# A change to a kernel

A Trainium2 kernel in raw Bass. Each change is traced through the code before it is run; then its result is given, and at the end why.

## The inputs

From the reference program:

~~~python
D_MODEL = 1024
BATCH = 1
SEQ = 256
DEPTH = 1
HEAD_DIM = 64
N_MOBA_HEADS = 6
N_DIFF_HEADS = 6
N_SB_HEADS = 6
DIFF_QK_DIM = HEAD_DIM // 2
MOBA_BLOCK = 256
MOBA_TOPK = 3
MOBA_Q_CHUNK = 64
Q_BLOCK = 128
D_FF = 2816
N_BRANCH = 3
LN_EPS = 1e-5
SUBLN_EPS = 1e-5
MOBA_W = N_MOBA_HEADS * HEAD_DIM
DIFF_QK_W = N_DIFF_HEADS * 2 * DIFF_QK_DIM
DIFF_V_W = N_DIFF_HEADS * HEAD_DIM
SB_W = N_SB_HEADS * HEAD_DIM
IN_SIZES = (MOBA_W, MOBA_W, MOBA_W, DIFF_QK_W, DIFF_QK_W, DIFF_V_W, SB_W, SB_W, SB_W, N_BRANCH * D_MODEL)
N_IN = 3 * MOBA_W + 2 * DIFF_QK_W + DIFF_V_W + 3 * SB_W + N_BRANCH * D_MODEL
F32 = jnp.float32
DEPTH_2 = 2
N_A_LAYERS = DEPTH_2 // 2
N_B_LAYERS = DEPTH_2 - N_A_LAYERS
CONV_WIDTH = 3
N_HEADS = 16
HEAD_DIM_2 = D_MODEL // N_HEADS
N_KV_GROUPS = 4
HEADS_PER_GROUP = N_HEADS // N_KV_GROUPS
CMP_BLOCK = 32
CMP_STRIDE = 16
CMP_HIDDEN = 4 * HEAD_DIM_2
SEL_BLOCK = 64
N_SELECT = 16
WINDOW = 512
N_KV_SLOTS = 6
QUERY_CHUNK = 32
EPS = 1e-6
def setup_inputs(seed=0):
    out = dict(first_inputs(seed))
    for name, value in second_inputs(seed + 1).items():
        if name != "x":
            out[name + "_2"] = value
    return out
def setup_inputs(seed=0):
    import zlib
    import numpy as np
    out = dict(_drawn_inputs(seed))
    spreads = {}
    factors = {'b_gate': 8.0,
     'diff_lambda': 3.325,
     'diff_subln_g': 8.0,
     'ffn_norm_2': 3.505,
     'kv_norm_2': 8.0,
     'cmp_pos_2': 2.876,
     'cmp_b1_2': 41.066,
     'k_norm_2': 8.0,
     'q_norm_2': 8.0}
    for name, (base, spread) in spreads.items():
        noise = np.random.default_rng([zlib.crc32(name.encode()), seed]).standard_normal(out[name].shape)
        drawn = base * np.exp(spread * noise) if base else spread * noise
        out[name] = __import__('jax').numpy.asarray(drawn.astype(out[name].dtype))
    for name, factor in factors.items():
        out[name] = (out[name] * factor).astype(out[name].dtype)
    return out
~~~

## The kernel

This version passes the check below. Parts that the changes do not touch are left out, as marked.

~~~python
from contextlib import ExitStack
import concourse.bass as bass
from concourse import mybir
F32 = mybir.dt.float32
F32R = mybir.dt.float32r
BF16 = mybir.dt.bfloat16
ALU = mybir.AluOpType
ACT = mybir.ActivationFunctionType
AX = mybir.AxisListType
P = 128
D = 1024
KC = D // P
S = 256
NT = S // P
# ... lines 15 to 21 left out
HD = 64
# ... lines 23 to 30 left out
DIFF_SCALE = 32.0 ** -0.5
MASKED = -1e30
N_CMP = 15
GROUPS = 4
PER_GROUP = 4
# ... lines 36 to 38 left out
CONV_W, POS, CMP_B, Q_NORM, K_NORM, SUBLN, ROWS = 0, 24, 56, 60, 61, 64, 65
# ... lines 40 to 45 left out
def two_block_kernel(nc, t, out):
# ... lines 47 to 50 left out
    with ExitStack() as ctx:
        def sb(name, shape, dt=F32):
            return ctx.enter_context(nc.sbuf_tensor(name, shape, dt))
        def sem(name):
            return ctx.enter_context(nc.semaphore(name))
# ... lines 56 to 62 left out
        z_sb = sb("z_sb", [P, NT, D])
        xT = sb("xT", [P, KC, 2, S], F32R)
        xT_hi, xT_lo = xT[:, :, 0, :], xT[:, :, 1, :]
# ... lines 66 to 75 left out
        ident = sb("ident", [P, P])
        ident_b = sb("ident_b", [P, P], BF16)
        cols = sb("cols", [P, 80])
        bank = [ctx.enter_context(nc.psum_tensor(f"bank{i}", [P, 512], F32)) for i in range(8)]
        Y = [[bank[2], bank[3]], [bank[6], bank[7]]]
# ... lines 81 to 100 left out
        k_cmp = sb("k_cmp", [P, 2, 2 * 16])
        key_n = sb("key_n", [P, 2, NT, S])
        kc_n = sb("kc_n", [GROUPS * 16, 2 * HD])
        v_cmp = sb("v_cmp", [P, GROUPS, PER_GROUP * HD])
        xc_hi, xc_lo, hid_row, cmp_w2, hid, hid_v, key_sq, key_ms, cmp_bias, kc_sq, kc_ms = layer_memory([
            ("xc_hi", [P, 2, XC], F32R), ("xc_lo", [P, 2, XC], F32R),
            ("hid_row", [CMP_ROWS, 2, CMP_HID], F32),
            ("cmp_w2", [P, 2, 2, HD], F32), ("hid", [P, 2, 2, GROUPS * 16], F32),
            ("hid_v", [P, 2, GROUPS, PER_GROUP, 32], F32),
            ("key_sq", [P, 2, NT, S], F32), ("key_ms", [P, 2, 2, NT * GROUPS], F32),
            ("cmp_bias", [P, 2, 2], F32), ("kc_sq", [GROUPS * 16, HD], F32),
            ("kc_ms", [GROUPS * 16, 4], F32)])
        NQ = D // HD
        wg, wg_hi, wg_lo, branch_gate, q_ms, qT, sel_p, sel_pT, cmp_p, cmp_pT, cmp_mask, cmp_valid, cmp_row, sel_max, sel_sum, \
            sel_coef, sel_add = layer_memory([
                ("wg", [P, KC, 3 * NQ], F32), ("wg_hi", [P, KC, 3 * NQ], F32R), ("wg_lo", [P, KC, 3 * NQ], F32R),
                ("branch_gate", [P, NT, 3 * NQ], F32), ("q_ms", [P, 2, 2, NQ], F32),
                ("qT", [P, 2, PER_GROUP, S], F32),
                ("sel_p", [P, 2, 3, 512], F32), ("sel_pT", [P, 2, 3, 512], F32),
                ("cmp_p", [P, NT, NQ, 32], F32), ("cmp_pT", [P, NT, GROUPS, P], F32),
                ("cmp_mask", [P, NT, 16], F32), ("cmp_valid", [P, NT, 16], F32), ("cmp_row", [P, 2, NT, NQ], F32),
# ... lines 122 to 127 stand in the diff
            ("hT_hi", [P, FC, S], F32R), ("hT_lo", [P, FC, S], F32R),
            ("silu", [P, NT, 256], F32), ("h", [P, NT, 256], F32)])
        conv_v, conv_a, conv_c, conv_y, _, yT_hi, yT_lo, conv_b = layer_memory([
            ("conv_v", [P, KC, S + 2], F32), ("conv_a", [P, KC, S], F32), ("conv_c", [P, 2, 512], F32),
            ("conv_y", [P, 2, 512], F32), ("y_pad", [P, 16], F32), ("yT_hi", [P, KC, S], F32R), ("yT_lo", [P, KC, S], F32R),
# ... lines 133 to 194 left out
        keyT_psum = sem("keyT_psum")
        keys_ready = sem("keys_ready")
        values_ready = sem("values_ready")
        loaded_wg = sem("loaded_wg")
        wg_high = sem("wg_high")
# ... lines 200 to 206 stand in the diff
        q_rstd = sem("q_rstd")
        q_normed = sem("q_normed")
        qT_psum = sem("qT_psum")
        qT_ready = sem("qT_ready")
        cmp_masks = sem("cmp_masks")
        cmp_scored = sem("cmp_scored")
        cmp_shifted = sem("cmp_shifted")
        cmp_exped = sem("cmp_exped")
        cmp_weighted = sem("cmp_weighted")
# ... lines 216 to 222 stand in the diff
        sel_weighed = sem("sel_weighed")
        selT_psum = sem("selT_psum")
        selT_act = sem("selT_act")
        selT_dve = sem("selT_dve")
        sel_out = sem("sel_out")
        attended = sem("attended")
# ... lines 229 to 282 left out
        def normed_at(n, tt, which=None):
# ... lines 284 to 288 left out
        MOBA, DIFF, STICK = range(3)
# ... lines 290 to 322 left out
        UNITS = 2 * GROUPS
        Q_IN = [[0, 1], [6, 7]]
        Q_T = [[1, 2], [6, 7]]
        SCORES = [[3, 4, 5], [0, 1, 2]]
        CMP_OUT = [6, 7]
# ... lines 328 to 345 left out
        def _(sp):
# ... lines 347 to 377 left out
            for n, kind in enumerate(phases):
                s0 = first_slab[n]
                if kind == FFN:
# ... lines 381 to 391 left out
                    if n == 0:
                        for at, src in ((CONV_W, t["conv_w_2"][0].rearrange("w (k p) -> (w k) p", p=P)),
                                        (POS, t["cmp_pos_2"].rearrange("a (c q) d -> (a c) (q d)", q=2)),
                                        (CMP_B, t["cmp_b1_2"].rearrange("a (b p) -> (a b) p", p=P))):
                            sp.dma_start(z_sb[at:at + src.shape[0], 0, 0:P], src).then_inc(loaded_rows, 16)
                        for at, src in ((Q_NORM, t["q_norm_2"]), (K_NORM, t["k_norm_2"]), (SUBLN, t["diff_subln_g"])):
                            for twice in range(2):
                                sp.dma_start(z_sb[at:at + src.shape[0], 0, twice * HD:(twice + 1) * HD], src).then_inc(loaded_rows, 16)
                        sp.dma_start(z_sb[:, 1, 0:P], t["diff_lambda"][0].rearrange("a d -> (a d)").partition_broadcast(P)).then_inc(loaded_lam, 16)
# ... lines 401 to 480 left out
            def step(ins):
                made[0] += 1
                ins.then_inc(pool_step, 1)
                pool.wait_ge(pool_step, made[0])
# ... lines 485 to 538 left out
        def _(act):
# ... lines 540 to 574 left out
            for n, kind in enumerate(phases):
                s0 = first_slab[n]
                if kind == MIXER:
                    def tile_out(tile):
                        what = TILES[tile]
                        if what[0] in QKV:
                            _, blocks, first = QKV[what[0]]
                            act.wait_ge(slab_used, s0 + MIX_SLABS.index((tile, 1)) + 1)
                            for i in range(blocks // 2):
# ... lines 584 to 588 left out
                                nc.scalar.activation(qk[:, at:first + 2 * i + 2, :], src, ACT.Copy,
                                                     scale=HD ** -0.5 if queries else 1.0).then_inc(pair_read[tile % 2], 1)
# ... lines 591 to 601 left out
                    def logs_of(u):
# ... lines 603 to 607 left out
                        nc.scalar.activation(p, p, ACT.Exp, scale=-1.0).then_inc(logs, 1)
                        act.wait_ge(logs, k + 2)
                        nc.scalar.activation(p, p, ACT.Ln, bias=1.0).then_inc(logs, 1)
                    def weights_of(u):
                        b = u // HEADS
                        if b == STICK:
                            p = prob[:, u % 2, :]
                            act.wait_ge(score_read, u + 1)
                            nc.scalar.activation(p, p, ACT.Exp).then_inc(prob_ready, 1)
                            return
                        scale = HD ** -0.5 if b == MOBA else DIFF_SCALE
# ... lines 619 to 627 left out
                    def transposed(u):
# ... lines 629 to 631 left out
                        nc.scalar.activation(probT[:, u % 2, :], bank[6][:, 0:BW], ACT.Copy).then_inc(probT_ready, 1)
                    def pair_out(p, src):
# ... lines 634 to 636 left out
                        nc.scalar.activation(oT_hi[:, p % BC, :], src, ACT.Copy).then_inc(oT_high, 1)
                    def pair_begins(p):
# ... lines 639 to 644 left out
                        nc.scalar.activation(o_f, bank[7][:, 0:S], ACT.Copy).then_inc(o_copied, 1)
                        act.wait_ge(o_copied, k + 1)
                        nc.scalar.activation(ms_d, o_f, ACT.Square).then_inc(o_square, 1)
                    def pair_roots(p):
# ... lines 649 to 652 left out
                        nc.scalar.activation(o_root, o_root, ACT.Exp, scale=-0.5).then_inc(o_rstd, 1)
# ... lines 654 to 687 left out
                if kind == CONV:
                    split_to(s0 + 4)
                    for half in range(2):
                        act.wait_ge(slab_used, s0 + 2 * half + 2)
# ... lines 692 to 695 left out
                    for j in range(4):
# ... lines 697 to 701 left out
                        nc.scalar.activation(conv_c[:, j % 2, :], bank[4 * (j % 2)][:], ACT.Copy).then_inc(conv_c_ready, 1)
                        split_to(k + 1 + LEAD)
                        act.wait_ge(conv_y_ready, j + 1)
                        nc.scalar.activation(yT_hi[:, 2 * j:2 * j + 2, :], conv_y[:, j % 2, :].rearrange("p (k m) -> p k m", k=2),
                                             ACT.Copy).then_inc(yT_high, 1)
                    boundary(n)
                if kind == KV:
                    split_to(s0 + 4)
                    act.wait_ge(xc_zero, 1)
                    nc.scalar.activation(tokens_of(xc_hi)[:, :, GROUPS, 0:32:2], cols[:, POS:POS + 32].rearrange("p (a c) -> p a c", a=2),
                                         ACT.Copy).then_inc(xc_high, 1)
# ... lines 713 to 715 left out
                    def keys_out(slot, used):
# ... lines 717 to 720 left out
                        for tt in range(NT):
                            nc.scalar.activation(v[:, tt, :], bank[2 * slot + tt][:, S:2 * S], ACT.Copy).then_inc(values_ready, 1)
# ... lines 723 to 725 left out
                    for kv in range(2):
                        for gp in range(2):
                            src = bank[4 + kv][HD * gp:HD * (gp + 1), :].rearrange("p (b m) -> p b m", b=2)
                            for on in range(2):
                                nc.scalar.activation(tokens_of(xc_hi)[HD * on:HD * (on + 1), kv, gp:GROUPS:2, 0:S - on], src[:, :, on:S],
                                                     ACT.Copy).then_inc(xc_high, 1)
# ... lines 732 to 735 left out
                    def hidden_out(kv):
                        act.wait_ge(slab_used, s0 + 8 + 2 * kv)
                        nc.scalar.activation(hid_row[:, kv, :], bank[6 + kv][0:CMP_ROWS, 0:CMP_HID], ACT.Copy).then_inc(hid_rows, 1)
# ... lines 739 to 752 left out
                    nc.scalar.activation(kc_sq[:], bank[6][0:GROUPS * 16, 0:HD], ACT.Square, accum_out=kc_ms[:, 0:1]).then_inc(kc_squared, 1)
                if kind == NSA:
                    act.wait_ge(loaded_wg, 16)
                    nc.scalar.activation(wg_hi[:], wg[:], ACT.Copy).then_inc(wg_high, 1)
                    def squares(j, tt):
# ... lines 758 to 761 left out
                        nc.scalar.activation(z_sb[:, tt, 512 * j:512 * (j + 1)], bank[Q_IN[j][tt]][:], ACT.Square).then_inc(q_squared, 1)
# ... lines 763 to 769 left out
                    def exponentials(w):
                        act.wait_ge(sel_neg, w + 1)
                        if w >= 2:
                            act.wait_ge(selT_psum, w - 1)
                            act.wait_ge(sel_weighed, w - 1)
                        for tt in range(NT):
                            for r in range(PER_GROUP):
                                b, at = score_place(tt, r)
                                ins = nc.scalar.activation(sel_p[:, w % 2, b, at], bank[SCORES[w % 2][b]][:, at], ACT.Exp,
                                                           bias=sel_max[:, w % 2, tt * PER_GROUP + r:tt * PER_GROUP + r + 1],
                                                           accum_out=sel_sum[:, w % 2, tt, r:r + 1])
                        ins.then_inc(sel_exped, 1)
                    def transposed_weights(w):
                        act.wait_ge(selT_psum, w + 1)
                        if w >= 2:
                            act.wait_ge(sel_out, w - 1)
                        for b in range(2):
# ... lines 787 to 798 stand in the diff
                    for tt in range(NT):
# ... lines 800 to 815 stand in the diff
                if kind == FFN:
                    f = ffn_number[n]
                    def hidden(j):
                        act.wait_ge(hT_psum, token_before[n] + j + 1)
                        nc.scalar.activation(hT_hi[:, 2 * j:2 * j + 2, :],
                                             hidden_bank(n, j)[:].rearrange("p (c m) -> p c m", c=2),
                                             ACT.Copy).then_inc(hT_high, 1)
                    def feature_tile(j):
# ... lines 824 to 827 left out
                        for fb in range(2):
                            nc.scalar.activation(silu[:, fb, :], FEATURES[j % 2][fb][:, S:2 * S], ACT.Copy).then_inc(low_half, 1)
                        act.wait_ge(hT_ready, before)
                        for fb in range(2):
                            nc.scalar.activation(h[:, fb, :], FEATURES[j % 2][2 + fb][:, S:2 * S], ACT.Copy).then_inc(low_half, 1)
# ... lines 833 to 836 left out
                        nc.scalar.activation(hT_hi[:, 2 * j:2 * j + 2, :], h[:], ACT.Copy).then_inc(hT_high, 1)
# ... lines 838 to 853 left out
                    if n == 0:
                        act.wait_ge(lam_dots, 1)
                        nc.scalar.activation(lam_col[:, 2:4], lam_col[:, 0:2], ACT.Exp).then_inc(lam_exp, 1)
# ... lines 857 to 863 left out
        def _(dve):
            steps = [0]
            def step(ins):
                steps[0] += 1
                ins.then_inc(dve_step, 1)
                dve.wait_ge(dve_step, steps[0])
# ... lines 870 to 903 left out
            def layer_norm(n, tt, factor):
# ... lines 905 to 909 left out
                nc.vector.tensor_scalar(stats[:, 4 * tt + 2:4 * tt + 3], stats[:, 4 * tt + 1:4 * tt + 2], LN_EPS / factor ** 2, None,
                                        ALU.add).then_inc(spread, 1)
            def layer_norm_apply(n, tt):
# ... lines 913 to 918 left out
                nc.vector.scalar_tensor_tensor(out=xt, in0=xt, scalar=rstd, in1=gain[:, 1, :],
                                               op0=ALU.mult, op1=ALU.add).then_inc(normed, 1)
            def rms_norm(n, tt):
                dve.wait_ge(squared, NT * rms_uses[n] + tt + 1)
                nc.vector.tensor_scalar(stats[:, 10 + 2 * tt:11 + 2 * tt], stats[:, 8 + tt:9 + tt], 1.0 / D, RMS_EPS,
                                        ALU.mult, ALU.add).then_inc(spread, 1)
# ... lines 925 to 945 left out
            def small_columns():
                dve.wait_ge(cols_psum, 1)
                nc.vector.tensor_copy(cols[:, 0:ROWS], bank[7][:, 0:ROWS]).then_inc(cols_ready, 1)
                dve.wait_ge(cols_ready, 1)
            def small_parameters():
# ... lines 951 to 954 left out
                nc.vector.tensor_reduce(lam_col[:, 0:2], dots, AX.X, ALU.add).then_inc(lam_dots, 1)
# ... lines 956 to 960 left out
            for n, kind in enumerate(phases):
                s0 = first_slab[n]
                if kind == MIXER:
                    def tile_out(tile):
# ... lines 965 to 976 left out
                        elif what[0] == "gate":
                            _, b, half = what
# ... lines 979 to 983 left out
                            for tt in range(NT):
                                nc.vector.tensor_tensor(gates[:, tt, at], src[tt][:], b_gate[:, b, at], ALU.add).then_inc(gate_sum, 1)
                            dve.wait_ge(gate_sum, 4 * b + 2 * half + 2)
                            nc.vector.engine_nop().then_inc(pair_read[tile % 2], 2)
                        elif what[0] == "branch":
                            _, b, half = what
                            at = slice(half * 512, (half + 1) * 512)
                            dve.wait_ge(slab_used, s0 + branch_slab(b, half) + 1)
                            for tt in range(NT):
                                dve.wait_ge(gated, 4 * b + 2 * half + tt + 1)
# ... lines 994 to 1002 left out
                    def maxima_of(u):
# ... lines 1004 to 1007 left out
                        scale = HD ** -0.5 if b == MOBA else DIFF_SCALE
# ... lines 1009 to 1052 left out
                    def pair_spread(p):
                        dve.wait_ge(o_sums, p - BC + 1)
                        nc.vector.tensor_scalar(ms_d, bank[7][:, S:2 * S], 1.0 / HD, SUBLN_EPS, ALU.mult, ALU.add).then_inc(o_spread, 1)
# ... lines 1056 to 1135 left out
                if kind == KV:
# ... lines 1137 to 1150 left out
                    nc.vector.tensor_tensor(tokens_of(xc_lo)[:, :, GROUPS, 0:32:2], cols[:, POS:POS + 32].rearrange("p (a c) -> p a c", a=2),
                                            tokens_of(xc_hi)[:, :, GROUPS, 0:32:2].bitcast(F32), ALU.subtract).then_inc(xc_ready, 1)
# ... lines 1153 to 1155 left out
                    def keys_spread(slot):
# ... lines 1157 to 1159 left out
                        nc.vector.tensor_scalar(ms, ms, 1.0 / HD, RMS_EPS, ALU.mult, ALU.add).then_inc(key_spread, 1)
                    def keys_norm(slot):
                        dve.wait_ge(key_rstd, slot + 1)
                        dve.wait_ge(values_ready, NT * (slot + 1))
                        for tt in range(NT):
                            each = key_ms[:, slot, 1, tt * GROUPS:(tt + 1) * GROUPS].unsqueeze(2).to_broadcast([P, GROUPS, HD])
# ... lines 1166 to 1172 left out
                    for kv in range(2):
                        dve.wait_ge(xc_high, 1 + 4 * (kv + 1))
                        for gp in range(2):
                            src = bank[4 + kv][HD * gp:HD * (gp + 1), :].rearrange("p (b m) -> p b m", b=2)
                            for on in range(2):
                                part = slice(HD * on, HD * (on + 1))
                                nc.vector.tensor_tensor(tokens_of(xc_lo)[part, kv, gp:GROUPS:2, 0:S - on], src[:, :, on:S],
                                                        tokens_of(xc_hi)[part, kv, gp:GROUPS:2, 0:S - on].bitcast(F32), ALU.subtract).then_inc(xc_ready, 1)
# ... lines 1181 to 1201 left out
                    nc.vector.tensor_scalar(kc_ms[:, 1:2], kc_ms[:, 0:1], 1.0 / HD, RMS_EPS, ALU.mult, ALU.add).then_inc(kc_spread, 1)
# ... lines 1203 to 1211 left out
                if kind == NSA:
                    dve.wait_ge(wg_high, 1)
                    nc.vector.tensor_tensor(wg_lo[:], wg[:], wg_hi[:].bitcast(F32), ALU.subtract).then_inc(wg_ready, 1)
                    def queries_spread(j, tt):
                        dve.wait_ge(q_squared, NT * j + tt + 1)
                        ms = q_ms[:, j, 0, 8 * tt:8 * (tt + 1)]
                        step(nc.vector.tensor_reduce(ms, z_sb[:, tt, 512 * j:512 * (j + 1)].rearrange("p (h d) -> p h d", h=8), AX.X, ALU.add))
                        nc.vector.tensor_scalar(ms, ms, 1.0 / HD, RMS_EPS, ALU.mult, ALU.add).then_inc(q_spread, 1)
                    def queries_norm(j, tt):
                        dve.wait_ge(q_rstd, NT * j + tt + 1)
                        for gp in range(2):
                            at = 256 * gp
                            each = q_ms[:, j, 1, 8 * tt + 4 * gp:8 * tt + 4 * gp + 4].unsqueeze(2).to_broadcast([P, PER_GROUP, HD])
                            ins = nc.vector.tensor_tensor(q_n[:, tt, j, :].rearrange("p (r g d) -> p r g d", r=PER_GROUP, g=2)[:, :, gp, :],
# ... lines 1226 to 1243 stand in the diff
                    def per_query(x):
                        return x[:].unsqueeze(2).to_broadcast([P, NT, NQ, 16])
                    def per_head(x):
                        return x.unsqueeze(3).to_broadcast([P, NT, NQ, 16])
                    def row_maxima(w):
                        dve.wait_ge(sel_scored, w + 1)
                        if w >= 2:
                            dve.wait_ge(sel_exped, w - 1)
                        for b in range(3):
                            heads = 4 if b == 0 else 2
                            to = sel_max[:, w % 2, 0:4] if b == 0 else sel_max[:, w % 2, 2 + 2 * b:4 + 2 * b]
                            ins = nc.vector.tensor_reduce(to, bank[SCORES[w % 2][b]][:].rearrange("p (r m) -> p r m", r=heads), AX.X, ALU.max)
                        step(ins)
                        nc.vector.tensor_scalar(sel_max[:, w % 2, :], sel_max[:, w % 2, :], -1.0, None, ALU.mult).then_inc(sel_neg, 1)
                    def transposed_weights(w):
                        dve.wait_ge(selT_psum, w + 1)
                        if w >= 2:
                            dve.wait_ge(sel_out, w - 1)
                        nc.vector.tensor_copy(sel_pT[:, w % 2, 2, :], bank[SCORES[w % 2][2]][:]).then_inc(selT_dve, 1)
                    def weigh(w):
                        g, branch = w // 2, 1 + w % 2
                        dve.wait_ge(sel_exped, w + 1)
                        dve.wait_ge(branch_gates, 1)
                        step(nc.vector.reciprocal(sel_sum[:, w % 2, :, :], sel_sum[:, w % 2, :, :]))
                        gate = branch_gate[:].rearrange("p t (h c) -> p t h c", c=3)[:, :, PER_GROUP * g:PER_GROUP * (g + 1), branch]
                        nc.vector.tensor_tensor(sel_coef[:, w % 2, :, :], sel_sum[:, w % 2, :, :], gate, ALU.mult).then_inc(sel_weighed, 1)
                    def add_unit(w):
                        g = w // 2
# ... lines 1272 to 1277 stand in the diff
                        nc.vector.tensor_tensor(zg, zg, sel_add[:].rearrange("p (t n) -> p t n", t=NT), ALU.add).then_inc(attended, 1)
# ... lines 1279 to 1305 stand in the diff
                    dve.wait_ge(branch_gates, 1)
                    gate = branch_gate[:].rearrange("p t (h c) -> p t h c", c=3)[:, :, :, 0]
# ... lines 1308 to 1322 stand in the diff
                            row_maxima(w + 2)
                    evacuate_input(inputs_before(n) + 1, HALVES_FIRST[0:2])
                    add_unit(UNITS - 1)
                    evacuate_input(inputs_before(n) + 1, HALVES_FIRST[2:4], 2)
                    boundary(n, 1.0, s0 + 8)
                if kind == FFN:
# ... lines 1329 to 1365 left out
                    def keys_out(slot, b):
                        dve.wait_ge(keyT_psum, slot + 1)
                        nc.vector.tensor_scalar((k_sel, k_win)[slot][:].rearrange("p b m -> p (b m)"), bank[b][:],
                                                cols[:, K_NORM + 1 + slot:K_NORM + 2 + slot], None, ALU.mult).then_inc(keys_ready, 1)
# ... lines 1370 to 1390 left out
        def _(pe):
            def product(o, x_hi, x_lo, wh, wl, first, last_one, shared=False):
                nc.tensor.matmul(o, x_lo, wh, start=first, stop=False, skip_group_check=shared)
                nc.tensor.matmul(o, x_hi, wl, start=False, stop=False, skip_group_check=shared)
                return nc.tensor.matmul(o, x_hi, wh, start=False, stop=last_one, skip_group_check=shared)
# ... lines 1396 to 1411 left out
            def project(n, s0, slabs, lhs_hi, lhs_lo, ready, second_free=None, behind_first=None):
                def part(d, tiles, known=False):
                    hi, lo = slab_view((s0 + d) % SLOTS, 2, D)
                    each = [(c, slice(tt * P, (tt + 1) * P), slice(half * 512, (half + 1) * 512), Y[tt][half][:])
# ... lines 1416 to 1475 left out
            def token_slab(k, kh, width, at, dst, shared=False, tiles=range(NT)):
                hi, lo = slab_view(k % SLOTS, 4, width)
                each = [(c, tt, slice(tt * P, (tt + 1) * P)) for c in range(4) for tt in tiles]
# ... lines 1479 to 1519 left out
            for n, kind in enumerate(phases):
# ... lines 1521 to 1614 left out
                if kind == MIXER:
                    def slab(d, tokens=range(NT)):
# ... lines 1617 to 1622 left out
                        elif what[0] == "branch":
# ... lines 1624 to 1626 left out
                            for c in range(BC):
                                for tt in range(NT):
                                    toks = slice(tt * P, (tt + 1) * P)
# ... lines 1630 to 1645 left out
                    def scores(u):
                        b, hd = u // HEADS, u % HEADS
                        if before(u) > 0:
                            pe.wait_ge(score_read, before(u))
                        for m in range(2 if b == DIFF else 1):
                            dst = bank[4 + (m if b == DIFF else u % 2)]
                            size = 32 if b == DIFF else HD
                            rows_at = slice(HD * (hd % 2) + 32 * m, HD * (hd % 2) + 32 * m + size)
                            q, key = qk[rows_at, 2 * BC * b + hd // 2, :], qk[rows_at, 2 * BC * b + BC + hd // 2, :]
                            if b == STICK:
                                for tt in range(NT):
                                    toks = slice(tt * P, (tt + 1) * P)
                                    o = dst[:, 2 * tt * P:(2 * tt + 1) * P]
                                    nc.tensor.matmul(o, q[:, toks], key[:, toks], start=True, stop=False)
                                    nc.tensor.matmul(o, ident_b[:], near[:], start=False, stop=True)
                                ins = nc.tensor.matmul(dst[:, P:2 * P], q[:, P:S], key[:, 0:P], start=True, stop=True)
                            else:
                                nc.tensor.matmul(dst[:, ROWS_A], q[:, 0:P], key[:, 0:P], start=True, stop=True)
                                ins = nc.tensor.matmul(dst[:, ROWS_B], q[:, P:S], key, start=True, stop=True)
                        ins.then_inc(scored, 1)
                    def transpose_weights(u):
                        side = 0 if u // HEADS == DIFF else u % 2
                        pe.wait_ge(prob_ready, u + 1)
                        if u > 0:
                            pe.wait_ge(probT_ready, u)
                        for i in range(3):
                            ins = nc.tensor.transpose(bank[6][:, i * P:(i + 1) * P], prob[:, side, i * P:(i + 1) * P], ident[:])
                        ins.then_inc(probT_psum, 1)
                    def outputs(u):
                        b, hd = u // HEADS, u % HEADS
                        pe.wait_ge(probT_ready, u + 1)
                        if hd == 0:
                            for name in (["v of moba, sb"], ["v of diff"], ["k, v of sb"])[b]:
                                projected(name)
                        if u % 2 == 0 and u > 0:
                            p = u // 2 - 1
                            if p // BC == DIFF:
                                pe.wait_ge(o_spread, p - BC + 1)
                            else:
                                pe.wait_ge(oT_ready, p + 1)
                        dst = bank[7][HD * (hd % 2):HD * (hd % 2 + 1), :]
                        v = [v_mix[:, tt, b * BW + hd * HD:b * BW + (hd + 1) * HD] for tt in range(NT)]
                        p = probT[:, u % 2, :]
                        nc.tensor.matmul(dst[:, 0:P], v[0], p[:, 0:P], start=True, stop=True)
                        nc.tensor.matmul(dst[:, P:S], v[0], p[:, P:2 * P], start=True, stop=False)
                        nc.tensor.matmul(dst[:, P:S], v[1], p[:, 2 * P:3 * P], start=False, stop=True).then_inc(o_psum, 1)
# ... lines 1692 to 1730 left out
                    project(n, s0 + 32, KC // 2, xT_hi, xT_lo, lambda d: pe.wait_ge(xT_ready, first_input + (2 if d < 2 else 4)),
                            behind_first=second_half)
                if kind == CONV:
# ... lines 1734 to 1752 left out
                    project(n, s0 + 12, KC // 2, yT_hi, yT_lo, lambda d: pe.wait_ge(yT_ready, d + 1),
# ... lines 1754 to 1789 left out
                if kind == NSA:
                    def transpose_queries(j):
                        pe.wait_ge(q_normed, NT * (j + 1))
                        for rp in range(2):
                            for r in range(2):
                                for tt in range(NT):
                                    at = slice((2 * rp + r) * P, (2 * rp + r + 1) * P)
                                    o = bank[Q_T[j][rp]][:, r * S + tt * P:r * S + (tt + 1) * P]
                                    ins = nc.tensor.transpose(o, q_n[:, tt, j, at], ident[:])
                            ins.then_inc(qT_psum, 1)
# ... lines 1800 to 1810 stand in the diff
                        if tt == NT - 1:
                            ins.then_inc(slab_used, 1)
                        elif kh == 1:
                            ins.then_inc(queries_psum, 1)
# ... lines 1815 to 1826 left out
                    def scores(w):
                        g, keys = w // 2, (k_sel, k_win)[w % 2]
                        key = keys[HD * (g % 2):HD * (g % 2 + 1), g // 2, :]
                        if w >= 2:
                            pe.wait_ge(selT_act, w - 1)
                            pe.wait_ge(selT_dve, w - 1)
                        banks = [bank[i] for i in SCORES[w % 2]]
                        for b in range(3):
                            heads = 4 if b == 0 else 2
                            o = banks[b][:].rearrange("p (r m) -> p r m", r=heads)[:, :, (S - P) * (b > 0):]
                            nc.tensor.matmul(o, ident_b[:], causal[:].unsqueeze(1).to_broadcast([P, heads, P]), start=True, stop=False,
                                             skip_group_check=True)
                        for tt in range(NT):
                            for r in range(PER_GROUP):
                                b, at = score_place(tt, r)
                                ins = nc.tensor.matmul(banks[b][:, at], query(g, r, tt), key[:, 0:P * (tt + 1)], start=False, stop=True,
                                                       skip_group_check=True)
                        ins.then_inc(sel_scored, 1)
                    def transpose_weights(w):
                        pe.wait_ge(sel_exped, w + 1)
                        for b in range(3):
                            for i in range(4):
                                at = slice(i * P, (i + 1) * P)
                                ins = nc.tensor.transpose(bank[SCORES[w % 2][b]][:, at], sel_p[:, w % 2, b, at], ident[:])
                        ins.then_inc(selT_psum, 1)
                    def outputs(w):
                        g, values = w // 2, (v_sel, v_win)[w % 2]
                        pe.wait_ge(selT_act, w + 1)
                        pe.wait_ge(selT_dve, w + 1)
                        if w >= 2:
                            pe.wait_ge(attended, w - 1)
                        for tt in range(NT):
                            for r in range(PER_GROUP):
                                b, at = score_place(tt, r)
                                o = bank[6 + w % 2][:, (tt * PER_GROUP + r) * HD:(tt * PER_GROUP + r + 1) * HD]
                                for key_tile in range(tt + 1):
                                    p = sel_pT[:, w % 2, b, at.start + key_tile * P:at.start + (key_tile + 1) * P]
                                    ins = nc.tensor.matmul(o, p, values[:, key_tile, g * HD:(g + 1) * HD], start=key_tile == 0, stop=key_tile == tt)
# ... lines 1865 to 1903 stand in the diff
                            scores(w + 2)
                    first_input = 4 * (inputs_before(n) + 1)
                    pe.wait_ge(attended, UNITS // 2)
                    transpose_input(z_sb, HALVES_FIRST[0:2])
                    outputs(UNITS - 1)
                    project(n, s0 + 4, KC // 2, xT_hi, xT_lo, lambda d: pe.wait_ge(xT_ready, first_input + (2 if d < 2 else 4)),
                            second_free=lambda: pe.wait_ge(attended, UNITS),
                            behind_first=lambda: transpose_input(z_sb, HALVES_FIRST[2:4]))
# ... lines 1912 to 1930 left out
~~~

## The check

Each version is built for the chip and then run in the instruction-level simulator with its race detector on. The run must end, and the outputs must be finite and agree with the reference within bounds. A version can fail by a data race, a semaphore race, a deadlock, NaN or inf, wrong values, a read of memory that it has not written, or a refusal by the build. The simulator fills memory that was never written with NaN and refuses most reads of bytes that still belong to an earlier tile.

## Change 1, to the kernel above

~~~diff
--- before.py
+++ after.py
@@ -122,6 +122,7 @@
                 ("sel_max", [P, 2, 8], F32), ("sel_sum", [P, 2, NT, PER_GROUP], F32), ("sel_coef", [P, 2, NT, PER_GROUP], F32),
                 ("sel_add", [P, 512], F32)])
         q_n = sel_pT[:].rearrange("p a b c -> p (a b c)")[:, 0:NT * D].rearrange("p (t n c) -> p t n c", t=NT, n=2)
+        gate_rows = sel_add[0:3 * NQ, 0:S]
         cmp_l = sel_add[:].rearrange("p (t h n) -> p t h n", t=NT, h=NQ)
         _, hT_hi, hT_lo, silu, h = layer_memory([
             ("h_pad", [P, 32], F32),
@@ -200,7 +201,12 @@
         wg_ready = sem("wg_ready")
         gates_psum = sem("gates_psum")
         queries_psum = sem("queries_psum")
+        gate_rows_out = sem("gate_rows_out")
+        gatesT_psum = sem("gatesT_psum")
+        gates_out = sem("gates_out")
         gates_exped = sem("gates_exped")
+        cmp_masked = sem("cmp_masked")
+        cmp_added = sem("cmp_added")
         branch_gates = sem("branch_gates")
         q_squared = sem("q_squared")
         q_spread = sem("q_spread")
@@ -216,7 +222,6 @@
         cmpT_psum = sem("cmpT_psum")
         cmpT_ready = sem("cmpT_ready")
         cmp_out = sem("cmp_out")
-        z_started = sem("z_started")
         sel_scored = sem("sel_scored")
         sel_neg = sem("sel_neg")
         sel_exped = sem("sel_exped")
@@ -787,12 +792,12 @@
                             ins = nc.scalar.activation(sel_pT[:, w % 2, b, :], bank[SCORES[w % 2][b]][:], ACT.Copy)
                         ins.then_inc(selT_act, 1)
                     exponentials(0)
-                    act.wait_ge(gates_psum, 1)
-                    nc.scalar.activation(branch_gate[:].rearrange("p t n -> p (t n)"), bank[2][:, 0:NT * 3 * NQ], ACT.Exp,
-                                         scale=-1.0).then_inc(gates_exped, 1)
+                    act.wait_ge(gates_out, 1)
+                    nc.scalar.activation(branch_gate[:], branch_gate[:], ACT.Exp, scale=-1.0).then_inc(gates_exped, 1)
                     transposed_weights(0)
+                    exponentials(1)
                     split_to(s0 + 7)
-                    exponentials(1)
+                    exponentials(2)
                     act.wait_ge(cmp_shifted, 1)
                     nc.scalar.activation(cmp_l, cmp_l, ACT.Exp).then_inc(cmp_exped, 1)
                     transposed_weights(1)
@@ -800,16 +805,9 @@
                         act.wait_ge(cmpT_psum, tt + 1)
                         nc.scalar.activation(cmp_pT[:, tt, :, :].rearrange("p g m -> p (g m)"), bank[CMP_OUT[tt]][:], ACT.Copy)\
                             .then_inc(cmpT_ready, 1)
-                    for tt in range(NT):
-                        act.wait_ge(cmp_out, tt + 1)
-                        for half in range(2):
-                            nc.scalar.activation(z_sb[:, tt, 512 * half:512 * (half + 1)], bank[CMP_OUT[half]][:], ACT.Copy)\
-                                .then_inc(z_started, 1)
-                        if tt == 0:
-                            exponentials(2)
-                    for w in range(2, UNITS):
-                        if w > 2:
-                            exponentials(w)
+                    transposed_weights(2)
+                    for w in range(3, UNITS):
+                        exponentials(w)
                         transposed_weights(w)
                     evacuate_input(inputs_before(n) + 1, HALVES_FIRST)
                     boundary(n)
@@ -1226,18 +1224,18 @@
                                                           bank[Q_IN[j][tt]][:, at:at + 256].rearrange("p (r d) -> p r d", r=PER_GROUP),
                                                           each, ALU.mult)
                         ins.then_inc(q_normed, 1)
-                    def queries_out(j):
-                        for rp in range(2):
-                            dve.wait_ge(qT_psum, 2 * j + rp + 1)
-                            nc.vector.tensor_scalar(qT[:, j, 2 * rp:2 * rp + 2, :].rearrange("p r m -> p (r m)"), bank[Q_T[j][rp]][:],
-                                                    cols[:, Q_NORM:Q_NORM + 1], HD ** -0.5, ALU.mult, ALU.mult).then_inc(qT_ready, 1)
+                    def queries_out(j, rp):
+                        dve.wait_ge(qT_psum, 2 * j + rp + 1)
+                        nc.vector.tensor_scalar(qT[:, j, 2 * rp:2 * rp + 2, :].rearrange("p r m -> p (r m)"), bank[Q_T[j][rp]][:],
+                                                cols[:, Q_NORM:Q_NORM + 1], HD ** -0.5, ALU.mult, ALU.mult).then_inc(qT_ready, 1)
                     queries_spread(0, 0)
                     queries_norm(0, 0)
                     queries_spread(0, 1)
                     queries_norm(0, 1)
                     queries_spread(1, 0)
                     split_to(s0 + 4)
-                    queries_out(0)
+                    queries_out(0, 0)
+                    queries_out(0, 1)
                     queries_norm(1, 0)
                     queries_spread(1, 1)
                     split_to(s0 + 5)
@@ -1272,6 +1270,14 @@
                         dve.wait_ge(sel_weighed, w + 1)
                         dve.wait_ge(sel_out, w + 1)
                         each = sel_coef[:, w % 2, :, :].rearrange("p t r -> p (t r)").unsqueeze(2).to_broadcast([P, NT * PER_GROUP, HD])
+                        if w == 0:
+                            for tt in range(NT):
+                                at = slice(tt * PER_GROUP, (tt + 1) * PER_GROUP)
+                                ins = nc.vector.tensor_tensor(z_sb[:, tt, 0:S].rearrange("p (r d) -> p r d", d=HD),
+                                                              bank[6][:].rearrange("p (r d) -> p r d", d=HD)[:, at, :], each[:, at, :], ALU.mult)
+                            ins.then_inc(attended, 1)
+                            dve.wait_ge(attended, 1)
+                            return
                         step(nc.vector.tensor_tensor(sel_add[:].rearrange("p (r d) -> p r d", d=HD),
                                                      bank[6 + w % 2][:].rearrange("p (r d) -> p r d", d=HD), each, ALU.mult))
                         zg = z_sb[:, :, 256 * g:256 * (g + 1)]
@@ -1279,27 +1285,40 @@
                         dve.wait_ge(attended, w + 1)
                     row_maxima(0)
                     queries_norm(1, 1)
+                    dve.wait_ge(gates_psum, 1)
+                    nc.vector.tensor_copy(gate_rows, bank[2][0:3 * NQ, 0:S]).then_inc(gate_rows_out, 1)
+                    queries_out(1, 0)
+                    dve.wait_ge(gatesT_psum, 1)
+                    gate_of = branch_gate[:].rearrange("p t n -> p (t n)")
+                    nc.vector.tensor_copy(gate_of, bank[2][:, S:S + NT * 3 * NQ]).then_inc(gates_out, 1)
+                    queries_out(1, 1)
                     split_to(s0 + 6)
-                    queries_out(1)
-                    gate_of = branch_gate[:].rearrange("p t n -> p (t n)")
                     dve.wait_ge(gates_exped, 1)
                     step(nc.vector.tensor_scalar(gate_of, gate_of, 1.0, None, ALU.add))
                     nc.vector.reciprocal(gate_of, gate_of).then_inc(branch_gates, 1)
+                    row_maxima(1)
                     transposed_weights(0)
                     weigh(0)
-                    row_maxima(1)
+                    top, total = cmp_row[:, 0, :, :], cmp_row[:, 1, :, :]
+                    def masked(j):
+                        dve.wait_ge(cmp_scored, j + 1)
+                        for gp in range(2):
+                            for tt in range(NT):
+                                o = cmp_l[:, tt, :, :].rearrange("p (j g r) n -> p j g r n", j=2, g=2)[:, j, gp, :, :]
+                                src = bank[6 + j][:, tt * S:(tt + 1) * S].rearrange("p (j r g n) -> p j r g n", j=2, r=PER_GROUP, g=2)[:, j, :, gp, :]
+                                mask = cmp_mask[:, tt, :].unsqueeze(1).to_broadcast([P, PER_GROUP, 16])
+                                ins = nc.vector.tensor_tensor(o, src, mask, ALU.add)
+                        ins.then_inc(cmp_masked, 1)
                     dve.wait_ge(cmp_masks, 1)
-                    dve.wait_ge(cmp_scored, 1)
-                    top, total = cmp_row[:, 0, :, :], cmp_row[:, 1, :, :]
-                    for gp in range(2):
-                        for tt in range(NT):
-                            o = cmp_l[:, tt, :, :].rearrange("p (j g r) n -> p j g r n", j=2, g=2)[:, :, gp, :, :]
-                            src = bank[6][:, tt * S:(tt + 1) * S].rearrange("p (j r g n) -> p j r g n", j=2, r=PER_GROUP, g=2)[:, :, :, gp, :]
-                            mask = cmp_mask[:, tt, :].unsqueeze(1).unsqueeze(1).to_broadcast([P, 2, PER_GROUP, 16])
-                            ins = nc.vector.tensor_tensor(o, src, mask, ALU.add)
-                    step(ins)
+                    masked(0)
+                    row_maxima(2)
+                    masked(1)
+                    dve.wait_ge(cmp_masked, 2)
                     step(nc.vector.tensor_reduce(top, cmp_l, AX.X, ALU.max))
                     nc.vector.tensor_tensor(cmp_l, cmp_l, per_head(top), ALU.subtract).then_inc(cmp_shifted, 1)
+                    transposed_weights(1)
+                    weigh(1)
+                    add_unit(0)
                     dve.wait_ge(cmp_exped, 1)
                     step(nc.vector.tensor_reduce(total, cmp_l, AX.X, ALU.add))
                     step(nc.vector.reciprocal(total, total))
@@ -1308,15 +1327,23 @@
                     step(nc.vector.tensor_tensor(total, total, gate, ALU.mult))
                     step(nc.vector.tensor_tensor(cmp_l, cmp_l, per_query(cmp_valid), ALU.mult))
                     nc.vector.tensor_tensor(cmp_p[:, :, :, 0:16], cmp_l, per_head(total), ALU.mult).then_inc(cmp_weighted, 1)
-                    transposed_weights(1)
-                    weigh(1)
-                    row_maxima(2)
+                    row_maxima(3)
+                    transposed_weights(2)
+                    weigh(2)
+                    def add_compressed(tt):
+                        dve.wait_ge(cmp_out, tt + 1)
+                        nc.vector.tensor_tensor(z_sb[:, tt, 0:S], bank[CMP_OUT[0]][:, 0:S], z_sb[:, tt, 0:S], ALU.add)
+                        nc.vector.tensor_copy(z_sb[:, tt, S:2 * S], bank[CMP_OUT[0]][:, S:2 * S])
+                        nc.vector.tensor_copy(z_sb[:, tt, 2 * S:4 * S], bank[CMP_OUT[1]][:]).then_inc(cmp_added, 1)
+                    add_compressed(0)
+                    add_compressed(1)
+                    dve.wait_ge(cmp_added, NT)
+                    row_maxima(4)
                     split_to(s0 + 7)
-                    row_maxima(3)
-                    dve.wait_ge(z_started, 2 * NT)
-                    add_unit(0)
-                    for w in range(2, UNITS):
+                    for w in range(3, UNITS):
                         transposed_weights(w)
+                        if w == 3:
+                            add_unit(1)
                         weigh(w)
                         add_unit(w - 1)
                         if w + 2 < UNITS:
@@ -1800,11 +1827,14 @@
                     def branch_gate_sums():
                         pe.wait_ge(wg_ready, 1)
                         for c in range(KC):
-                            for tt in range(NT):
-                                toks = slice(tt * P, (tt + 1) * P)
-                                ins = product(bank[2][:, tt * 3 * NQ:(tt + 1) * 3 * NQ], xT_hi[:, c, toks], xT_lo[:, c, toks], wg_hi[:, c, :],
-                                              wg_lo[:, c, :], c == 0 and tt == 0, c == KC - 1, shared=True)
+                            ins = product(bank[2][0:3 * NQ, 0:S], wg_hi[:, c, :], wg_lo[:, c, :], xT_hi[:, c, :], xT_lo[:, c, :], c == 0, c == KC - 1)
                         ins.then_inc(gates_psum, 1)
+                    def transpose_gates_back():
+                        pe.wait_ge(gate_rows_out, 1)
+                        for tt in range(NT):
+                            ins = nc.tensor.transpose(bank[2][:, S + tt * 3 * NQ:S + (tt + 1) * 3 * NQ], gate_rows[:, tt * P:(tt + 1) * P],
+                                                      ident[0:3 * NQ, 0:3 * NQ])
+                        ins.then_inc(gatesT_psum, 1)
                     def queries_at(j, kh, tt):
                         pe.wait_ge(xT_ready, 4 * inputs_before(n) + 2 * tt + kh + 1)
                         ins = token_slab(s0 + 2 * j + kh, kh, 512, slice(0, 512), lambda tt: bank[Q_IN[j][tt]][:], tiles=[tt])
@@ -1865,39 +1895,52 @@
                         ins.then_inc(sel_out, 1)
                     pe.wait_ge(qT_ready, 2)
                     pe.wait_ge(consts, 2)
+                    def compressed_scores(j):
+                        pe.wait_ge(qT_ready, 2 * j + 2)
+                        for tt in range(NT):
+                            for r in range(PER_GROUP):
+                                at = tt * S + (j * PER_GROUP + r) * 32
+                                ins = nc.tensor.matmul(bank[6 + j][:, at:at + 32], qT[:, j, r, tt * P:(tt + 1) * P], k_cmp[:, j, :], start=True, stop=True)
+                        ins.then_inc(cmp_scored, 1)
+                    def compressed_out(tt):
+                        for g in range(GROUPS):
+                            o = bank[CMP_OUT[g // 2]][:, (g % 2) * S:(g % 2 + 1) * S]
+                            ins = nc.tensor.matmul(o, cmp_pT[:, tt, g, :], v_cmp[:, g, :], start=True, stop=True)
+                        ins.then_inc(cmp_out, 1)
                     scores(0)
                     branch_gate_sums()
                     transpose_queries(1)
+                    transpose_gates_back()
+                    pe.wait_ge(gates_out, 1)
+                    scores(1)
                     transpose_weights(0)
-                    pe.wait_ge(gates_exped, 1)
-                    scores(1)
                     pe.wait_ge(qT_ready, 4)
-                    for tt in range(NT):
-                        for j in range(2):
-                            for r in range(PER_GROUP):
-                                at = tt * S + (j * PER_GROUP + r) * 32
-                                ins = nc.tensor.matmul(bank[6][:, at:at + 32], qT[:, j, r, tt * P:(tt + 1) * P], k_cmp[:, j, :], start=True, stop=True)
-                    ins.then_inc(cmp_scored, 1)
+                    compressed_scores(0)
                     scores(2)
+                    compressed_scores(1)
                     transpose_weights(1)
+                    pe.wait_ge(cmp_masked, 2)
+                    outputs(0)
+                    scores(3)
                     pe.wait_ge(cmp_weighted, 1)
+                    pe.wait_ge(attended, 1)
                     for tt in range(NT):
                         for g in range(GROUPS):
                             p = cmp_p[:, tt, PER_GROUP * g:PER_GROUP * (g + 1), :].rearrange("p r n -> p (r n)")
                             ins = nc.tensor.transpose(bank[CMP_OUT[tt]][:, g * P:(g + 1) * P], p, ident[:])
                         ins.then_inc(cmpT_psum, 1)
+                    transpose_weights(2)
                     pe.wait_ge(cmpT_ready, NT)
-                    for tt in range(NT):
-                        if tt > 0:
-                            scores(3)
-                            pe.wait_ge(z_started, 2 * tt)
-                        for g in range(GROUPS):
-                            o = bank[CMP_OUT[g // 2]][:, (g % 2) * S:(g % 2 + 1) * S]
-                            ins = nc.tensor.matmul(o, cmp_pT[:, tt, g, :], v_cmp[:, g, :], start=True, stop=True)
-                        ins.then_inc(cmp_out, 1)
-                    pe.wait_ge(z_started, 2 * NT)
-                    outputs(0)
-                    for w in range(2, UNITS):
+                    compressed_out(0)
+                    scores(4)
+                    pe.wait_ge(cmp_added, 1)
+                    compressed_out(1)
+                    transpose_weights(3)
+                    pe.wait_ge(cmp_added, NT)
+                    outputs(1)
+                    outputs(2)
+                    scores(5)
+                    for w in range(4, UNITS):
                         transpose_weights(w)
                         outputs(w - 1)
                         if w + 2 < UNITS:
~~~

### Trace

**Step 1. The hunks.**
- H1: new view `gate_rows = sel_add[0:48, 0:256]`, aliasing `cmp_l` and `sel_add`.
- H2, H3: semaphores `gate_rows_out`, `gatesT_psum`, `gates_out`, `cmp_masked`, `cmp_added` added; `z_started` removed.
- H4 (ACT): gate Exp in place on `branch_gate` after `gates_out`; `exponentials(1)`, `(2)` moved up.
- H5 (ACT): copies of banks 6 and 7 into `z_sb` removed; `transposed_weights(2)`, loop from 3.
- H6 (DVE): `queries_out(j, rp)` split.
- H7 (DVE): `add_unit(0)` writes `z_sb[:, tt, 0:256]` directly from bank 6.
- H8 (DVE): gate copies from bank 2; `masked(j)` reads bank 6+j; reordering.
- H9 (DVE): `add_compressed(tt)`; loop from 3 with an extra `add_unit(1)`.
- H10 (PE): gate product into `bank[2][0:48, 0:256]`; transposes into `bank[2][:, 256:352]`.
- H11 (PE): `compressed_scores(j)` into bank 6+j; new order.

**Step 2. Gate product and bank 2.** The stationary operand `wg[:, c, :]` is [128, 48], the moving `xT[:, c, :]` is [128, 256], the output [48, 256]. `start` is set only at c == 0. The three terms are wg_lo·xT_hi, wg_hi·xT_lo, wg_hi·xT_hi, the same as before. The product keeps its position after `scores(0)` and `qT_ready >= 2`, so `queries_out(0, 1)` has finished with bank 2.
The chain runs: DVE copy after `gates_psum`; PE transposes after `gate_rows_out`, [48, 128] into [128, 48] at columns 256:304 and 304:352; DVE copy of 256:352 after `gatesT_psum`; `scores(1)` (banks 0, 1, 2) after `gates_out`. The layout `(t n)` matches. Bank 1 was last read by `queries_out(0, 0)`, bank 0 by `queries_norm(0, 0)`, both covered earlier. Closed.

**Step 3. `gate_rows` against `cmp_l`.** Does `masked(0)` overwrite `sel_add` while PE reads it? DVE waited `gatesT_psum >= 1`, raised by the last transpose, long before. The Trainium skill (TensorE: Matmul & The Clock Gate) states that matmuls start and end in program order, so one increment covers both transposes. No overlap.

**Step 4. Banks 6 and 7, in PE order.**
- `transpose_queries(1)` writes both; `queries_out(1, 0/1)` read; `qT_ready >= 4` precedes `compressed_scores(0)`.
- `compressed_scores(0)`: bank 6, columns 0:128 and 256:384. `compressed_scores(1)`: bank 7, columns 128:256 and 384:512. `masked(j)` selects `[:, j, :, gp, :]`, offset j·128 in each 256, exactly those columns. The output view `(j g r)` is sliced consistently.
- `outputs(0)` overwrites bank 6 after `cmp_masked >= 2`.
- `add_unit(0)` reads bank 6 after `sel_out >= 1`; the compressed transposes wait `attended >= 1` and `cmp_weighted`. Bank 7's last reader `masked(1)` is covered by `cmp_masked`.
- ACT copies both; `compressed_out(0)` waits `cmpT_ready >= 2`.
- `compressed_out(1)` waits `cmp_added >= 1`. That increment sits on the third DVE instruction. The Trainium skill (PSUM — Partial Sum Buffer) calls the VectorE queue strict FIFO, and the two earlier instructions only need their bank 6 reads finished.
- `outputs(1)` (bank 7) and `outputs(2)` (bank 6) follow `cmp_added >= 2`.
- `outputs(3)` waits `attended >= 2`, which is `add_unit(1)`, the reader of bank 7.

Each handover has its wait.

**Step 5. `z_sb`.** `add_unit(0)` overwrites the squares at columns 0:256, last read by `queries_spread(0, tt)` under `step`. It waits on `attended >= 1` itself, so `add_compressed` reads finished data. Of the attention sum, columns 256:1024 are first written by the copies. Unit 1 (g = 0) adds after `dve.wait_ge(cmp_added, NT)`. Each column receives compressed, selected and window terms once. `add_unit(0)` leaves `sel_add` alone, so `cmp_l` survives; `add_unit(1)` writes it later, and `cmp_out` waits imply `cmp_weighted` completed.

**Step 6. Double-buffered slots (`w % 2`).**
- `sel_coef` slot 0: `weigh(0)`, `add_unit(0)`, `weigh(2)`: in order, with the `attended` self-wait between.
- `sel_coef` slot 1: `weigh(1)`, then `add_unit(1)` stands before `weigh(3)`, and its closing `dve.wait_ge(attended, w + 1)` orders them.
- Slot 0 again: `add_unit(2)` in trip w = 3, `weigh(4)` in trip w = 4. Last trip w = 7: `weigh(7)`, `add_unit(6)`, then `add_unit(7)`.
- `sel_sum`, `sel_p`: `exponentials(2)` waits `sel_weighed >= 1`, `selT_psum >= 1`.
- `sel_pT`: `transposed_weights(2)` waits `sel_out >= 1`, `(3)` waits `sel_out >= 2`. It aliases `q_n`; `selT_psum >= 1` follows `transpose_queries(1)` on PE.
- Score banks: ACT exps w, PE transposes after `sel_exped`, and `scores(w + 2)` waits both copies. `row_maxima(w)` precedes the exps through `sel_neg`.

The slots hold.

**Step 7. Is there a cycle?** Running the three streams:
- PE `scores(0)`, gates; DVE `row_maxima(0)`, `queries_norm(1, 1)`; PE `transpose_queries(1)`; DVE gate rows, `queries_out(1, 0)`; PE transposes back; DVE `gates_out`, `queries_out(1, 1)`.
- ACT `exponentials(0)`, gate Exp. PE `scores(1)`, `transpose_weights(0)`, `compressed_scores(0)`. DVE `row_maxima(1)`, copy 0, `weigh(0)`, `masked(0)`. ACT copy 0, `exponentials(1)`.
- PE `scores(2)`, `compressed_scores(1)`, `transpose_weights(1)`. DVE `row_maxima(2)`, `masked(1)`, `cmp_shifted`, copy 1, `weigh(1)`. PE `outputs(0)`; DVE `add_unit(0)`.
- ACT `exponentials(2)`, compressed Exp, copy 1. PE `scores(3)`; DVE `cmp_weighted`, `row_maxima(3)`; PE compressed transposes, `transpose_weights(2)`.
- DVE copy 2, `weigh(2)`; ACT `cmp_pT` copies, copy 2, `exponentials(3)` (`selT_psum >= 2`, `sel_weighed >= 2`, met).
- PE `compressed_out(0)`, `scores(4)`; DVE `add_compressed(0)`; PE `compressed_out(1)`, `transpose_weights(3)`; DVE `add_compressed(1)`, `row_maxima(4)`.
- PE `outputs(1)`, `outputs(2)` need nothing beyond `attended >= 1`; then ACT and DVE copy 3 (`sel_out >= 2`); PE `scores(5)`.
- DVE `add_unit(1)`, `weigh(3)`, `add_unit(2)`, `row_maxima(5)`. ACT `exponentials(4)` needs `sel_weighed >= 3`, met by `weigh(2)`. PE loop w = 4: `transpose_weights(4)`, `outputs(3)`, `scores(6)`.

Every wait has an earlier producer. The body of `split_to` is left out; ACT's `split_to(s0 + 7)` moved one call later, DVE's `split_to(s0 + 6)` and `split_to(s0 + 7)` moved later too but stay in sequence.

**Step 8. Semaphore counts.** `cmp_scored` now reaches 2, `cmp_masked` 2, `cmp_added` 2, `attended` 8, `sel_out` 8; each has one producing engine. `outputs` runs 0, 1, 2, then 3 to 6, then 7, so `sel_out` counts match `w + 1`. No printed use of `z_started` remains.

**Step 9. Same-engine neighbours.**
- DVE `gate_of`: the copy, then ACT's Exp, then the add after `gates_exped`.
- ACT in-place Exp waits `gates_out`.
- `masked(0)` and `masked(1)` write disjoint heads; the max waits `cmp_masked >= 2`.
- `sel_max` slot 0: `row_maxima(2)` waits `sel_exped >= 1`.
- `total` and `cmp_l` reads follow `cmp_exped`.
- Within `add_compressed` the three outputs are disjoint; each has one PSUM input. Only DVE reads banks 6 and 7 at that time; `scores(4)` writes banks 3 to 5.
- `add_unit(0)` has one PSUM input and a three-dimensional broadcast operand, legal on VectorE.

**Step 10. Forecast.** No fault follows from the printed lines. The riskiest new access is `outputs(2)` writing bank 6 with only `attended >= 1` of its own; `pe.wait_ge(cmp_added, NT)` closes it against `add_compressed(1)`. Next is the alias `gate_rows`/`cmp_l`, closed by `dve.wait_ge(gatesT_psum, 1)`. Residual risk lies in the left-out slab splitting and in the 48-column float32r stationary operand. The version is expected to pass.

Verdict before the run: it passes the check (chance of passing: 77 in 100).

### Result

The version passed the check. It also gave the right result on a Trainium2 chip.

## Why change 1 passed

A near version failed with a data race:

~~~text
PsumBankConflict: PSUM bank conflict (core 0): PE WRITE(bank6) and the earlier DVE READ(bank6) both use PSUM bank 6, partitions 0-31, and nothing orders them: the earlier instruction is DVE instruction #1009 and engine PE is only synchronized with DVE instructions through #1005.
Prior Instruction I-4808 : DVE TensorTensor out=[dt.float32@sel_add_set+256:[[512, 128], [1, 64]]] in=[dt.float32@bank6_set+256:[[512, 128], [32, 4], [1, 16]], dt.float32@cmp_mask_set+16:[[32, 128], [0, 4], [1, 16]]] op=AluOpType.add 
[cut]
~~~

From that version to this one:

~~~diff
--- before.py
+++ after.py
@@ -1306,5 +1306,5 @@
                             for tt in range(NT):
                                 o = cmp_l[:, tt, :, :].rearrange("p (j g r) n -> p j g r n", j=2, g=2)[:, j, gp, :, :]
-                                src = bank[6][:, tt * S:(tt + 1) * S].rearrange("p (j r g n) -> p j r g n", j=2, r=PER_GROUP, g=2)[:, j, :, gp, :]
+                                src = bank[6 + j][:, tt * S:(tt + 1) * S].rearrange("p (j r g n) -> p j r g n", j=2, r=PER_GROUP, g=2)[:, j, :, gp, :]
                                 mask = cmp_mask[:, tt, :].unsqueeze(1).to_broadcast([P, PER_GROUP, 16])
                                 ins = nc.vector.tensor_tensor(o, src, mask, ALU.add)
@@ -1901,5 +1901,5 @@
                             for r in range(PER_GROUP):
                                 at = tt * S + (j * PER_GROUP + r) * 32
-                                ins = nc.tensor.matmul(bank[6][:, at:at + 32], qT[:, j, r, tt * P:(tt + 1) * P], k_cmp[:, j, :], start=True, stop=True)
+                                ins = nc.tensor.matmul(bank[6 + j][:, at:at + 32], qT[:, j, r, tt * P:(tt + 1) * P], k_cmp[:, j, :], start=True, stop=True)
                         ins.then_inc(cmp_scored, 1)
                     def compressed_out(tt):
~~~

The change splits the compressed scores into `compressed_scores(0)` and `compressed_scores(1)`, and `masked(0)` starts reading once `cmp_scored` reaches 1. Between the two calls PE runs only `scores(2)`, which waits on `selT_act` and `selT_dve` reaching 1. DVE raises `selT_dve` in `transposed_weights(0)`, before `masked(0)`. So nothing orders the second group's matmuls after `masked(0)`; `pe.wait_ge(cmp_masked, 2)` comes later, before `outputs(0)`.

The version holds because `bank[6 + j]` puts group 0 in bank 6 and group 1 in bank 7, in the matmul and in `src` alike.

In the near version both used `bank[6]`. The message's earlier instruction reads `bank6_set+256` with `cmp_mask_set+16`, which is `masked(0)` at tt = 1. The message is cut before the PE instruction, but `compressed_scores(1)`, whose first output is at columns 128:160, is the only PE write to bank 6 between `compressed_scores(0)` and `pe.wait_ge(cmp_masked, 2)`. The columns are disjoint, yet the bank and quadrant are shared.

The rule comes from the Trainium skill (PSUM — Partial Sum Buffer): two engines on one bank and quadrant at once collide, even at different addresses. The message agrees. The kernel before the change also used bank 6 alone, protected by one `cmp_scored` increment after all 16 matmuls.

The trace in hindsight. Step 7 overstates one point: `outputs(1)` and `outputs(2)` also wait on `selT_act` and `selT_dve` reaching `w + 1` and follow `pe.wait_ge(cmp_added, NT)`, all met by then. Step 4 decided it: its columns (bank 6 at 0:128 and 256:384, bank 7 at 128:256 and 384:512) recount correctly. It never said that `compressed_scores(1)` is unordered against `masked(0)` and is safe only through the separate bank, so step 10 ranked `outputs(2)` and the `gate_rows` alias above that access. Step 7 rested on the left-out `split_to`, step 2 on the left-out place of `transpose_queries(0)`. The pass and the right result on the chip settle step 10's doubts about slab splitting and the 48-column float32r stationary operand.

To carry over. When one group of matmuls into PSUM is split so that its reader starts on the first part, check whether the later part writes the same bank and quadrant while that reader may still run. Disjoint columns do not protect it; a different bank or a wait on the reader does.
